# A change to a kernel

A Trainium2 kernel in raw Bass. Each change is traced through the code before it is run; then its result is given, and at the end why.

## The inputs

From the reference program:

~~~python
D_MODEL = 2048
BATCH = 1
SEQ = 256
DEPTH = 1
POOL_WIDTH = 1024
POOL_GROUPS = 4
POOL_WINDOWS = (2, 4, 8, 16)
POOL_GROUP_DIM = POOL_WIDTH // POOL_GROUPS
CONF_WIDTH = 1024
CONF_KERNEL = 31
SCONV_WIDTH = 1024
SCONV_KERNEL = 3
N_BRANCH = 3
OFF_POOL = POOL_WIDTH
OFF_CONF = OFF_POOL + 2 * CONF_WIDTH
OFF_SCONV = OFF_CONF + 3 * SCONV_WIDTH
D_IN = OFF_SCONV + N_BRANCH * D_MODEL
D_FF = 5504
FFN_KERNEL = 3
EPS = 1e-6
DEPTH_2 = 2
GRID_W = 64
CTX_LEN = 256
HD = 64
H_A = 8
D_A = H_A * HD
H_B = 12
HKV_B = 4
D_B = H_B * HD
KV_B = HKV_B * HD
H_C = 6
NOPE_C = 128
ROPE_DIM = 64
QK_C = NOPE_C + ROPE_DIM
V_C = 128
D_C = H_C * V_C
Q_LORA = 768
KV_LORA = 512
D_MIX = D_A + D_B + D_C
N_IN = 3 * D_A + D_B + 2 * KV_B + Q_LORA + KV_LORA + ROPE_DIM + D_MIX
NA_ROWS = 8
NA_COLS = 16
SW_WINDOW = 128
SW_BLOCK = 128
Q_BLOCK = 128
ROPE_BASE = 10000.0
ADA_SCALE = 0.5
NEG_INF = -1e30
_drawn_inputs = setup_inputs
def setup_inputs(seed=0):
    out = dict(first_inputs(seed))
    for name, value in second_inputs(seed + 1).items():
        if name != "x":
            out[name + "_2"] = value
    return out
def setup_inputs(seed=0):
    import zlib
    import numpy as np
    out = dict(_drawn_inputs(seed))
    spreads = {}
    factors = {'gate_b': 8.0,
     'pool_scale': 2.673,
     'conf_conv_b': 4.894,
     'conf_ln_g': 3.374,
     'conf_ln_b': 8.0,
     'ctx_2': 3.242,
     'norm_w_2': 8.0,
     'b_ada_2': 8.0,
     'qn_a_2': 8.0,
     'kn_a_2': 8.0,
     'rpb_a_2': 8.0,
     'qn_b_2': 8.0,
     'kn_b_2': 8.0,
     'sink_b_2': 8.0,
     'qa_norm_2': 8.0,
     'kva_norm_2': 8.0,
     'w_qb_2': 4.386,
     'qn_c_2': 8.0,
     'kn_c_2': 8.0}
    for name, (base, spread) in spreads.items():
        noise = np.random.default_rng([zlib.crc32(name.encode()), seed]).standard_normal(out[name].shape)
        drawn = base * np.exp(spread * noise) if base else spread * noise
        out[name] = __import__('jax').numpy.asarray(drawn.astype(out[name].dtype))
    for name, factor in factors.items():
        out[name] = (out[name] * factor).astype(out[name].dtype)
    return out
~~~

## The kernel

This version passes the check below. Parts that the changes do not touch are left out, as marked.

~~~python
from contextlib import ExitStack
import numpy as np
import concourse.bass as bass
from concourse import mybir
F32 = mybir.dt.float32
F32R = mybir.dt.float32r
ALU = mybir.AluOpType
ACT = mybir.ActivationFunctionType
AX_X = mybir.AxisListType.X
P = 128
D = 2048
S = 256
KD = D // P
EPS = 1e-6
SLOTS = 8
HI_SLOTS = 4
QW = 8 * P
BANKS = 4
# ... lines 19 to 34 left out
FF_GROUPS = FF_CH // FF_GROUP
FF_REST = FF_CH - FF_GROUPS * FF_GROUP
FF_K = 3
LAYERS = 2
HD = 64
H_A, H_B, HKV_B, H_C = 8, 12, 4, 6
QK_C = 192
# ... lines 42 to 54 left out
def weave(quarters, mods, before=0, lags=(0, 1, 2)):
# ... lines 56 to 76 left out
FFN_WEAVE = [weave([2] * 2 * FF_GROUP + [1] * KD, m, lags=(0, 3, 4)) for m in MOD_GROUPS]
REST_WEAVE = weave([2] * 2 * FF_REST + [1] * KD, [0] * (2 * FF_REST + KD))
Z_SPLIT = [(2, 6, 8), (4, 5, 7)]
# ... lines 80 to 84 left out
ROW_WEAVE = {name: weave([2] * len(m), m) for name, m in ROW_MODS.items()}
# ... lines 86 to 91 left out
Z_WEAVE = [weave([2] * Z_SPLIT[0][0], [0] * KD), weave([2] * Z_SPLIT[1][0], [0] * KD, Z_BEFORE)]
OUT_WEAVE = weave([2] * KD, MOD_OUT)
Z_MODS = [0, Z_BEFORE]
FFN_BLOCK = [sum(map(sum, MOD_GROUPS[:g])) // 8 for g in range(FF_GROUPS)]
FFN_AT = [3 * KD * g + 8 * FFN_BLOCK[g] for g in range(FF_GROUPS)]
# ... lines 97 to 119 left out
Q0, T0 = {}, {}
# ... lines 121 to 126 left out
    banks, free, last = [], [], {}
# ... lines 128 to 137 left out
BANK, FREE = _banks()
# ... lines 139 to 143 left out
def _converted():
    of = []
    for name, nq, _ in PHASES:
        own = set()
        if name == "ffn":
            own = {FFN_AT[g] + pos for g in range(FF_GROUPS) for e in FFN_WEAVE[g] for pos, _ in e["mods"]}
        elif name in ("z0", "z1"):
            l = int(name[1])
            own = {pos for e in Z_WEAVE[l] for pos, _ in e["pre"] + e["mods"]}
        elif name in ROW_WEAVE or name in ("c1", "out0"):
            own = {pos for e in ROW_WEAVE.get(name, C1_WEAVE if name == "c1" else OUT_WEAVE) for pos, _ in e["mods"]}
# ... lines 155 to 200 left out
def build(nc, stream, xT, ctxT, params, consts, natten, out):
    c_dram = nc.dram_tensor("c_dram", (2, P * KD), F32, kind="Internal").ap()
    resid = nc.dram_tensor("resid_dram", (P, KD * 2 * S), F32, kind="Internal").ap()
    KIB = 1024
# ... lines 205 to 210 left out
    def sb(name, shape, dt, where, off=0):
# ... lines 212 to 228 left out
    X = sb("X", [KD, 2 * S], F32, "x")
# ... lines 230 to 233 left out
    qkv = sb("qkv", [12, 2 * S], F32, "q")
    vtok = sb("vtok", [4, 6 * P], F32, "q", 24 * KIB)
    ckvcat = sb("ckvcat", [KV_LORA // P, 4 * S], F32R, "q", 22 * KIB)
    cqk = sb("cqk", [18, 2 * S], F32, "hcat")
# ... lines 238 to 252 left out
    kpe_sum = sb("kpe_sum", [8], F32, "small", o)[:, 0:4]; o += 8 * 4
# ... lines 254 to 287 left out
    csq = sb("csq", [4, 2 * S], F32, "q", 12 * KIB)
# ... lines 289 to 295 left out
    with ExitStack() as ctx:
        psum = ctx.enter_context(nc.psum_tensor("psum", [P, 8, 512], F32))
        def sem(name):
            return ctx.enter_context(nc.semaphore(name))
        raw_in = [sem(f"raw_in{i}") for i in range(SLOTS)]
        hi_ready = sem("hi_ready")
        lo_ready = sem("lo_ready")
        weights_used = sem("weights_used")
        psum_free = sem("psum_free")
# ... lines 305 to 331 left out
        cat_lo = sem("cat_lo")
# ... lines 333 to 366 left out
        t_ready = sem("t_ready")
        pt_ready = sem("pt_ready")
        o_ready = sem("o_ready")
        o_used = sem("o_used")
# ... lines 371 to 376 stand in the diff
        rk_ready = sem("rk_ready")
        spread_ready = sem("spread_ready")
        spread_used = sem("spread_used")
        ycat_hi = sem("ycat_hi")
# ... lines 381 to 402 left out
        ones = cv("ones")
        halves = cv("halves")
        jobs = []
        src_no = cat_no = pair_no = 0
        def job(name, srcs, n, width, scale=(), cat=(), after=None, roped=False, eps=EPS, at_=None, pairs=None):
# ... lines 408 to 419 left out
        JOBS_OF = {}
        def group(name, fill):
# ... lines 422 to 437 left out
        def running(name, acc, c, dst, pairs=None, eps=EPS):
# ... lines 439 to 445 left out
        def chunks_w(l):
            return 2 * S if l == 0 else S
        QROPE, KN, KR = 6, 9, 15
        LORA_SUMS = {"ckv": (3,), "cq": (2, 3)}
        LORA_ADDS = {"ckv": (0, 3), "cq": (3, 4)}
        LORA_BASE = {"ckv": 6, "cq": 0}
        def layer_jobs(l):
# ... lines 453 to 455 left out
            def heads(base, count, pname, width, roped):
# ... lines 457 to 480 left out
        ropes, ROPES_OF = [], {}
# ... lines 482 to 492 left out
        def projections(name, l):
            w = chunks_w(l)
            tiles_, items = [], {}
            def at_(u, *item):
                items.setdefault(u, []).append(item)
# ... lines 498 to 516 left out
            else:
                for t in range(11):
                    tiles_.append((Q0[f"c{l}"] + (C1_WEAVE if l else ROW_WEAVE["c0"])[t]["pos"], 2, 8, hcat, 0, 2 * S if t < 5 else w, qkv, t + 6 if t < 5 else t - 5))
                for t in range(12):
                    tiles_.append((Q0[f"kvb{l}"] + t, 1, 4, ckvcat, 0, 2 * S, cqk if t < 6 else qkv, KN + t if t < 6 else t - 6))
                for t in range(9):
                    tiles_.append((Q0[f"qb{l}"] + t, 1, 6, hcat, 10, w, cqk, QROPE + t // 3 if t % 3 == 0 else 2 * (t // 3) + t % 3 - 1))
                k0, v0, q0_ = 11, 17, 23
                ckv, cq = JOBS_OF[f"ckv{l}"][0], JOBS_OF[f"cq{l}"][0]
                if l == 0:
                    for m in range(4):
                        at_(m + 1, "part", ckv, m, m)
                    at_(5, "sum", ckv, 0, 1)
                    for m in range(6):
                        at_(6 + m, "part", cq, m, 5 + m)
                    at_(k0, "sum", cq, 0, 1)
                    at_(k0 + 1, "sum", cq, 1, 2)
                else:
                    at_(4, "sq", ckv, 0, 4, 3)
                    at_(5, "sum", ckv, 0, 4)
                    at_(9, "sq", cq, 0, 3, 7)
                    at_(10, "sum", cq, 0, 3)
                    at_(k0, "sq", cq, 3, 6, 10)
                    at_(k0 + 1, "sum", cq, 3, 6)
                at_(5, "fin", ckv)
                for m in range(5):
                    at_(6 + m, "cat", ckv, m)
                at_(k0 + 1, "fin", cq)
                at_(k0 + 1, "kpe")
# ... lines 546 to 590 stand in the diff
        Y_EARLY = 6
        Y_PLACE = KD - Y_EARLY
        tiles_of_c = [projections("c", l)[0] for l in range(LAYERS)]
        def copied(first, t):
            return first + t + 1 + BANKS
        pairs, PAIRS_OF = [], {}
        biases = []
        def pair_of(l, kind, c, qt):
            q0 = P * qt
            ctx_q = qt >= 2
            k0, nk = (S, S) if ctx_q else (0, 2 * S)
            nt = 2 * S // nk
            u = dict(no=len(pairs), kind=kind, c=c, nk=nk, nt=nt, k0=k0, q0=q0, bias=None, swa=None, sink=None,
                     scale=(QK_C if kind == "c" else HD) ** -0.5)
            halves_ = [slice(HD * a, HD * a + HD) for a in range(2)]
            def queries(ap):
                return [ap[:, q0 + P * t:q0 + P * t + P] for t in range(nt)]
            if kind == "a":
                u.update(qk=[[(queries(qkv[r, c, :]), qkv[r, 4 + c, k0:k0 + nk]) for r in halves_]], v=[P * c, P * c + HD],
                         nv=HD, y=X[:, c, q0:q0 + P * nt])
                if not ctx_q:
                    u["bias"] = len(biases)
                    biases.append((l, c, qt))
            elif kind == "b":
# ... lines 615 to 663 left out
        def _(sp):
# ... lines 665 to 667 left out
            def first(n):
                sp.wait_ge(weights_used, n + 1)
# ... lines 670 to 686 left out
            def load(n0, i):
                for k in range(SLOTS):
                    n = n0 + SLOTS * i + k
                    sp.wait_ge(weights_used, n + 1)
                    src = stream[n] if isinstance(n, int) else \
                        stream[bass.ds(n, 1)].rearrange("a p c -> p (a c)")
                    sp.dma_start(raw[:, k, :], src).then_inc(raw_in[k], 16)
            n = SLOTS
            while n < NQ:
# ... lines 696 to 702 left out
                else:
                    sp.wait_ge(weights_used, n + 1)
                    w = used(n, 0)
                    sp.dma_start(raw[:, n % SLOTS, 0:w], stream[n][:, 0:w]).then_inc(raw_in[n % SLOTS], 16)
# ... lines 707 to 713 left out
        def _(act):
            def hi(c, d=0):
# ... lines 716 to 719 left out
                act.wait_ge(raw_in[slot], 16 * (s // SLOTS + 1) + 16 // SLOTS * d)
                act.wait_ge(weights_used, (SQ[c - HI_SLOTS] + SLOTS if c >= HI_SLOTS else HI_SLOTS + c) + d + 1)
# ... lines 722 to 728 left out
            def squares(j, a, b):
                J = jobs[j]
                if J["name"] in SPLIT:
                    n, i = J["src0"], 2 * (split_no(j) % 2)
                    act.wait_ge(sq_used, n - (j > 0 and jobs[j - 1]["name"] in SPLIT))
                    act.activation(sq[:, i, 0:J["width"]], J["srcs"][0][0], ACT.Square)
                    act.drain()
                    act.activation(sq_hi[:, i + 1, 0:J["width"]], sq[:, i, 0:J["width"]], ACT.Copy).then_inc(sq_split, 1)
                    return
                for m in range(a, b):
# ... lines 739 to 743 left out
                    act.activation(sq[p0:p1, n % 4, 0:J["width"]], ap, ACT.Square).then_inc(sq_ready, 1)
            def lora_square(j, m):
                J = jobs[j]
                a0, adds = LORA_ADDS[J["name"]]
                src = qkv[:, LORA_BASE[J["name"]] + m, 0:J["width"]]
                if m == 0:
                    act.activation(J["srcs"][0][0], src, ACT.Square).then_inc(part_ready, 1)
                elif m <= adds:
# ... lines 752 to 754 left out
                    act.activation(sq[:, a % 2, 0:J["width"]], src, ACT.Square).then_inc(part_ready, 1)
                else:
                    act.wait_ge(part_used, a0 + adds)
                    act.wait_ge(sq_used, J["src0"] + 1)
                    act.activation(J["srcs"][1][0], src, ACT.Square).then_inc(sq_ready, 1)
# ... lines 760 to 773 left out
            def run_job(j):
                J = jobs[j]
# ... lines 776 to 841 left out
            for k in range(16):
                hi(C0["pool"] + k + AHEAD)
                if k % 2 == 1:
# ... lines 845 to 850 left out
                    act.drain().then_inc(psum_free, 1)
                    if t:
                        piece(PIECE["pooled"] + t - 1, 0, thirdcat, t - 1, 0)
            def sconv(i):
                for k in range(24):
# ... lines 856 to 860 left out
                    bank = (T0["sconv"] + k // 2) % BANKS
                    if k % 6 == 1:
                        of_tile(ACT.Copy, sig, bank, s, d, SIG["sconv"] + c, 4 * i, c0=S)
                    elif k % 2 == 1:
                        n = 2 * (4 * i + c) + (k % 6 == 5)
                        act.wait_ge(weights_used, s + d + SLOTS + 1)
                        if n >= 2:
                            act.wait_ge(sconv_added, n - 1)
                        act.activation(tmp[:, n % 2, S:2 * S], psum[:, bank, S:2 * S], ACT.Copy).then_inc(sconv_right, 1)
# ... lines 870 to 873 left out
            for k in range(2):
                hi(C0["mix"] + k + AHEAD)
                act.wait_ge(weights_used, Q0["mix"] + k + SLOTS + 1)
# ... lines 877 to 880 left out
            def branch(name, r):
                def body(i):
                    for k in range(24):
# ... lines 884 to 889 left out
                        if k % 3 == 2:
# ... lines 891 to 893 left out
                            if name != "br_c":
                                act.wait_ge(weights_used, s + d + SLOTS + 1)
# ... lines 896 to 929 left out
            def y_hi(l, g):
# ... lines 931 to 935 left out
                act.activation(hcat[:, at:at + b - a, 0:chunks_w(l)], X[:, a:b, 0:chunks_w(l)], ACT.Copy).then_inc(ycat_hi, 1)
            def col_root(l, g):
                act.wait_ge(mean_sq_ready, 6 * l + g + 1)
# ... lines 939 to 952 left out
            def ffn(weave_, c0, cb, n, g=0, at_=None, wide=None):
                for t, e in enumerate(weave_):
                    if wide is not None and 0 < t <= 2 * n:
                        ts = T0["ffn"] + 32 * wide + t - 1
                        act.wait_ge(weights_used, SQ[c0 + weave_[t - 1]["cpos"] + 1] + SLOTS + 1)
                        act.wait_ge(psum_free, BANKS + ts - 1)
                        act.activation(tmp[:, (t - 1) % 2, S:2 * S], psum[:, BANK[ts], S:2 * S], ACT.Copy).then_inc(up_right, 1)
# ... lines 960 to 1007 left out
            def projected(name, l):
                tiles_, items = projections(name, l)
                first = T0[f"{name}{l}"]
                for u, (s, nq) in enumerate(t[0:2] for t in tiles_):
# ... lines 1012 to 1017 left out
                        hi(SQ.index(s) + 1 + AHEAD)
                return items[len(tiles_):]
            def for_heads(todo, first, l):
                for it in sorted(todo, key=lambda it: it[0] not in ("sq", "part", "csq")):
# ... lines 1022 to 1038 stand in the diff
                        n = it[1]
                        act.wait_ge(vt_ready, n + 1)
                        act.activation(vtok[:, :, vts[n][1]:vts[n][1] + P],
                                       psum[:, 7, :].rearrange("p (t c) -> p t c", t=4),
                                       ACT.Copy).then_inc(vt_used, 1)
                    elif it[0] == "cat" and it[2] < len(jobs[it[1]]["cat"]):
                        cat_hi_part(jobs[it[1]], it[2])
                    elif it[0] == "sq":
                        act.wait_ge(psum_free, copied(first, it[4]))
                        squares(it[1], it[2], it[3])
# ... lines 1049 to 1054 stand in the diff
                minus, total, sink = column("minus", no), column("total", no), column("sink", no)
                act.wait_ge(max_ready, no + 1)
                if no >= 2:
                    act.wait_ge(t_ready, no - 1)
# ... lines 1059 to 1075 left out
            def gate(l, z):
                name, t = Z_TILE[l][z]
                of_tile(ACT.Tanh, tmp, BANK[T0[name] + t], SQ[C0[name] + 2 * t + 1], 0, SIG[f"z{l}"] + z, 0,
                        width=chunks_w(l), scale=0.5)
# ... lines 1080 to 1148 left out
        def _(vec):
            def fence():
                vec.drain()
# ... lines 1152 to 1162 left out
            def tile_done(s, d):
                vec.wait_ge(weights_used, s + d + SLOTS + 1)
            def axpy(dst, src, scalar):
                return vec.scalar_tensor_tensor(dst, src, scalar, dst, ALU.mult, ALU.add)
            def cat_lo_part(J, m):
# ... lines 1168 to 1176 left out
                last.then_inc(cat_lo, 1)
            def deviation(j, between=None):
                J = jobs[j]
# ... lines 1180 to 1196 left out
            def cat_chunk(j, m):
                J = jobs[j]
                if m < len(J["cat"]):
                    ap, parts, cat, k = J["cat"][m]
                    n = J["cat0"] + m
                    if m >= 2:
                        vec.wait_ge(cat_lo, n - 1)
# ... lines 1204 to 1304 left out
            for k in range(16):
                lo(C0["pool"] + k + AHEAD)
                if k % 2 == 1:
# ... lines 1308 to 1313 left out
                    shift, m, src = 1, 0, u
                    while shift < POOL_WINDOWS[t // 2]:
# ... lines 1316 to 1318 left out
                        shift, src = 2 * shift, upad[:, m, :]
# ... lines 1320 to 1327 left out
            def sconv(i):
                for k in range(24):
# ... lines 1330 to 1336 left out
                    bank = (T0["sconv"] + k // 2) % BANKS
                    if k % 6 == 1:
                        no = SIG["sconv"] + c
                        vec.wait_ge(sig_ready, no + 4 * i + 1)
                        vec.tensor_tensor(half[:, 2, :], psum[:, bank, 0:S], sig[:, no % 2, :], ALU.add).then_inc(psum_free, 1)
                        vec.drain().then_inc(sig_used, 1)
                    elif k % 2 == 1:
                        n = 2 * (4 * i + c) + (k % 6 == 5)
                        vec.wait_ge(sconv_right, n + 1)
                        vec.tensor_tensor(half[:, 3 * (n % 2), :], psum[:, bank, 0:S], tmp[:, n % 2, S:2 * S],
                                          ALU.add).then_inc(psum_free, 1)
# ... lines 1348 to 1366 left out
            for k in range(2):
                lo(C0["mix"] + k + AHEAD)
                for m in range(4):
                    t = 4 * k + m
                    vec.wait_ge(mixed_hi, t + 1)
                    vec.scalar_tensor_tensor(hcat[:, KB + t, 3 * S:4 * S], psum[:, BANK[T0["mix"] + t], 0:S],
                                             pv("pool_scale", t), hcat[:, KB + t, S:2 * S].bitcast(F32), ALU.mult,
                                             ALU.subtract).then_inc(psum_free, 1)
            vec.drain().then_inc(mixed_lo, 1)
            def branch(name):
                def body(i):
                    for k in range(24):
                        s, d = Q0[name] + k, 24 * i
                        lo(C0[name] + k + AHEAD, d)
                        if k % 3 == 1:
                            t = k // 3
                            vec.wait_ge(right_ready, SIG[name] - SIG["br_c"] + t + 8 * i + 1)
                            vec.tensor_tensor(right[:, t % 2, :], psum[:, (T0[name] + 2 * t) % BANKS, 0:S],
                                              right[:, t % 2, :], ALU.add).then_inc(psum_free, 1)
                            vec.drain().then_inc(logit_ready, 1)
                        if k % 3 == 2:
                            t = k // 3
                            no = SIG[name] + t
                            acc = pick(X, 8 * i + t, S, 2 * S)
                            product = psum[:, (T0[name] + 2 * t + 1) % BANKS, 0:S]
                            dst = acc if name == "br_c" else half[:, t % 2, :]
                            if name == "br_c":
                                tile_done(s, d)
                                vec.wait_ge(sig_ready, no + 8 * i + 1)
                                vec.tensor_tensor(dst, product, sig[:, no % 2, :], ALU.mult).then_inc(psum_free, 1)
                            else:
                                vec.wait_ge(branch_right, SIG[name] - SIG["br_a"] + t + 8 * i + 1)
                                vec.tensor_tensor(dst, product, tmp[:, 0, S:2 * S], ALU.add).then_inc(psum_free, 1)
# ... lines 1400 to 1407 left out
                            else:
                                n = PIECE["acc"] + t
                                vec.wait_ge(piece_lo, n + 8 * i + 1)
                                vec.tensor_tensor(tmp[:, n % 2, 0:S], acc, dst, ALU.add).then_inc(piece_ready, 1)
# ... lines 1412 to 1453 left out
            def y_lo(l, g):
                a, b = YCAT[g]
                w, at = chunks_w(l), (a + Y_PLACE) % KD
                vec.wait_ge(ycat_hi, len(YCAT) * l + g + 1)
                vec.tensor_tensor(hcat[:, at:at + b - a, 2 * S:2 * S + w], X[:, a:b, 0:w],
                                  hcat[:, at:at + b - a, 0:w].bitcast(F32), ALU.subtract).then_inc(ycat_lo, 1)
            def mean_squares(l, g):
# ... lines 1461 to 1482 stand in the diff
                else:
                    vec.reciprocal(st, st)
                    fence()
                    for dst, f in ((q_factor, QK_C ** -0.5), (q_minus, -QK_C ** -0.5)):
                        vec.tensor_scalar(dst[:, 2 * (g - 3):2 * (g - 3) + 2, 0:nb], st, f, None, ALU.mult)
                    fence()
            def scale_k(l, g):
                vec.wait_ge(spread_ready, 3 * l + g + 1)
                for h in range(2):
                    k, a = cqk[:, KN + 2 * g + h, :], HD * h
                    vec.scalar_tensor_tensor(k, k, qk_weight, psum[:, 7 - h, :], ALU.mult, ALU.mult)
                    kr = cqk[a:a + HD, KR + g, :]
                    last = vec.tensor_tensor(kr, kr, psum[a:a + HD, 7 - h, :], ALU.mult)
                last.then_inc(spread_used, 1)
            stage("acc_cat")
            def add_both(bank, j):
                xj = pick(X, j, 0, S)
                vec.tensor_tensor(xj, psum[:, bank, 0:S], xj, ALU.add)
                fence()
                vec.tensor_tensor(xj, psum[:, bank, S:2 * S], xj, ALU.add).then_inc(psum_free, 1)
                vec.drain().then_inc(x_tile, 1)
            def add_up(bank, j):
                xj = pick(X, j, 0, S)
                vec.tensor_tensor(xj, psum[:, bank, 0:S], xj, ALU.add).then_inc(psum_free, 1)
# ... lines 1507 to 1509 left out
            def add_halves(bank, j):
# ... lines 1511 to 1513 left out
                vec.tensor_tensor(xj, psum[:, bank, S:2 * S], xj, ALU.add).then_inc(psum_free, 1)
# ... lines 1515 to 1554 left out
            def ffn(weave_, c0, q0, t0, cb, block0, n, g=0, at_=None, wide=None):
                for t, e in enumerate(weave_):
# ... lines 1557 to 1565 left out
                    if t < 2 * n:
# ... lines 1567 to 1569 left out
                        if wide is None:
                            vec.tensor_tensor(up[:, :], psum[:, (t0 + t) % BANKS, 0:S], rst_of(JOBS_OF["norm2"][0]),
                                              ALU.mult).then_inc(psum_free, 1)
                        else:
                            vec.wait_ge(up_right, 2 * FF_GROUP * (wide - 1) + t + 1)
                            vec.tensor_tensor(up[:, :], psum[:, (t0 + t) % BANKS, 0:S], tmp[:, t % 2, S:2 * S],
                                              ALU.add).then_inc(psum_free, 1)
# ... lines 1577 to 1623 left out
            def gate0_products(name, e, out):
                for pos, a in e["mods"]:
# ... lines 1626 to 1628 left out
                    vec.wait_ge(raw_in[s % SLOTS], 16 * (s // SLOTS + 1))
# ... lines 1630 to 1636 left out
            def gate1_products(e):
                for pos, a in e["mods"]:
# ... lines 1639 to 1641 left out
                    vec.wait_ge(raw_in[s % SLOTS], 16 * (s // SLOTS + 1))
# ... lines 1643 to 1648 left out
            def square_low(j):
                w, i = jobs[j]["width"], 2 * (split_no(j) % 2)
# ... lines 1651 to 1653 left out
            def projected(name, l):
                tiles_, items = projections(name, l)
                for u, (s, nq) in enumerate(t[0:2] for t in tiles_):
# ... lines 1657 to 1667 left out
                    for_heads(items[u], l)
                    if nq == 2:
                        lo(SQ.index(s) + 1 + AHEAD)
                    w, dst, j = tiles_[u][5:8]
# ... lines 1672 to 1678 stand in the diff
                    if name == "c" and u == 26:
                        vec.drain().then_inc(c_first, 1)
                return items[len(tiles_):]
            def for_heads(todo, l):
                lows = [it[1] for it in todo if it[0] == "sqlo"]
                fins = [it for it in todo if it[0] == "fin"]
                for it in todo:
                    if it[0] == "sqlo" and not fins:
                        square_low(it[1])
                    elif it[0] == "fin":
                        deviation(it[1], between=(lambda: square_low(lows[0])) if lows else None)
                    elif it[0] == "kpe":
                        vec.tensor_tensor(qk_weight, pv("kn_cn", l), pv("qn_cn", l), ALU.mult)
                        vec.tensor_scalar(cqk[:, KR, :], qkv[:, 10, :], pv("kn_cr", l), None, ALU.mult)
                    elif it[0] == "rope":
# ... lines 1694 to 1696 left out
                        if r in ROPES_OF[f"b{l}"]:
# ... lines 1698 to 1701 left out
                            continue
# ... lines 1703 to 1769 left out
            def z_done(l, z):
# ... lines 1771 to 1773 left out
                vec.scalar_tensor_tensor(X[:, z, 0:w], tmp[:, no % 2, 0:w], 1.0, psum[:, BANK[T0[name] + t], 0:w], ALU.add,
                                         ALU.mult).then_inc(psum_free, 1)
# ... lines 1776 to 1806 left out
            for l in range(LAYERS):
# ... lines 1808 to 1876 left out
                def row_products(e):
                    for pos, a in e["mods"]:
                        s, (j, n, half_) = Q0["out0"] + pos, OUT_ROWS[a]
                        vec.wait_ge(raw_in[s % SLOTS], 16 * (s // SLOTS + 1))
                        for c in range(n):
                            part = gate_half[:, c, a // 2:a // 2 + 1]
# ... lines 1883 to 1912 left out
        def _(pe):
# ... lines 1914 to 1980 left out
            def first_two(name, ready):
                s, t, width = C0[name], T0[name], S
# ... lines 1983 to 2016 left out
            def sums(j, a, b):
                J = jobs[j]
# ... lines 2019 to 2030 left out
                for m in range(a, b):
                    _, sel, p0, p1 = J["srcs"][m]
                    n = J["src0"] + m
                    pe.wait_ge(sq_ready, n + 1)
                    src = J["srcs"][m][0] if J["at"] or added(j) else sq[p0:p1, n % 4, 0:w]
# ... lines 2036 to 2039 left out
            def cat_ready(j):
                J = jobs[j]
                pe.wait_ge(cat_lo, J["cat0"] + len(J["cat"]))
            pe.sem_inc(weights_used, SLOTS)
            HC = (hcat, 0, 2 * S, S)
            pe.wait_ge(psum_free, 1)
            for kk in range(KD):
# ... lines 2047 to 2053 left out
                if kk % 8 == 7:
                    last.then_inc(weights_used, 1)
# ... lines 2056 to 2065 left out
            for k in range(2):
                s = C0["mix"] + k
                pe.wait_ge(lo_ready, s + 1)
                for m in range(4):
                    t = 4 * k + m
                    pe.wait_ge(psum_free, FREE[T0["mix"] + t])
                    dst = psum[:, BANK[T0["mix"] + t], 0:S]
                    for c in range(2):
                        h, l_ = weight(s, P * (2 * m + c))
                        src = thirdcat[:, 2 * (t // 2) + c, :]
# ... lines 2076 to 2078 left out
                last.then_inc(weights_used, 1)
# ... lines 2080 to 2083 left out
            def branch_tile(s, ts, cat, c0, k0):
                pe.wait_ge(psum_free, FREE[ts])
# ... lines 2086 to 2091 left out
                last.then_inc(weights_used, 1)
# ... lines 2093 to 2105 left out
            def ln_at(t):
                if t == 1:
                    pe.wait_ge(conv_pool, 1)
                    pe.matmul(psum[:, 6, 0:S], ones, ln_sum[:, 0, :], start=True, stop=True).then_inc(mean_ready, 1)
                elif t == 7:
                    run_job(JOBS_OF["ln"][0])
            pe.wait_ge(piece_lo, PIECE["acc"] + 2)
# ... lines 2113 to 2117 left out
            wide_tile(C0["wo"], 0, T0["wo"], 0, S, ready=lambda q: pe.wait_ge(piece_lo, PIECE["acc"] + 8 * q + 8 + 2))
            tiles("wo", 16, 4, hcat, S, 2 * S, S, skip=1, wide=True)
            def down_tile(s, d, ts, td, nch):
                pe.wait_ge(psum_free, FREE[ts] + td)
# ... lines 2122 to 2124 left out
                last.then_inc(weights_used, 1)
            def late(q0, d, t0, td, nch, ready, halved, count):
                for first in (True, False):
                    if not first:
                        ready()
                    for t in range(count):
                        if first:
                            pe.wait_ge(psum_free, t0 + t + td + 1)
# ... lines 2133 to 2143 left out
                        if not first:
                            last.then_inc(weights_used, 1)
# ... lines 2146 to 2172 left out
            for g_ in range(FF_GROUPS):
                if g_ == 1:
                    pe.wait_ge(h2_lo, KD)
                ffn(FFN_WEAVE[g_], C0["ffn"] + FFN_C * g_, Q0["ffn"] + FFN_AT[g_], T0["ffn"] + 32 * g_,
                    FF_REST + FF_GROUP * g_, FFN_BLOCK[g_], FF_GROUP,
                    at_=JOBS_OF["hc0"][0] if g_ == FF_GROUPS - 2 else None, wide=0 < g_ < FF_GROUPS - 1, group=g_)
            def projected(name, l):
                tiles_, items = projections(name, l)
                first = T0[f"{name}{l}"]
                for u, (s, nq, nch, cat, k0, w) in enumerate(t[0:6] for t in tiles_):
# ... lines 2183 to 2186 left out
                    if name == "a" and l and u == 4:
                        ready = lambda q: pe.wait_ge(h_lo, jobs[JOBS_OF["hc1"][0]]["pair0"] + 4 * q + 4 + 2)
                    if name == "c" and u == 11:
                        cat_ready(JOBS_OF[f"ckv{l}"][0])
# ... lines 2191 to 2195 left out
                    tile(SQ.index(s), 0, first + u, 0, cat, 0, 2 * S, w, nq=nq, nch=nch, k0=k0, ready=ready,
                         rows=rows, rows_made=gate1_mods if l else gate0_mods, made=0 if l else ROWS0.get(f"{name}0", 0))
                return items[len(tiles_):]
            def for_heads(todo, first, l):
                for it in todo:
# ... lines 2201 to 2217 stand in the diff
                        pe.wait_ge(rk_ready, 3 * l + g + 1)
                        if g:
                            pe.wait_ge(spread_used, 3 * l + g)
                        else:
                            pe.wait_ge(vt_used, VTS_OF[f"c{l}"][0])
                        for h in range(2):
                            for b in range(4):
                                rk = col_stat[:, g, 4 * h + b:4 * h + b + 1].to_broadcast([P, P])
                                last = pe.transpose(psum[:, 7 - h, P * b:P * b + P], rk, cv("ident"))
                        last.then_inc(spread_ready, 1)
                    elif it[0] == "vt":
                        n, t = it[1], it[2]
                        pe.wait_ge(psum_free, copied(first, t))
# ... lines 2231 to 2294 left out
            def token_sums(j):
                J = jobs[j]
# ... lines 2297 to 2309 left out
            def last_out0(c, quarters=(0, 1), between=None):
                s, bank = C0["out0"] + OUT_WEAVE[-1]["cpos"], 5 if c else BANK[T0["out0"] + KD - 1]
                if not c:
                    pe.wait_ge(psum_free, FREE[T0["out0"] + KD - 1])
                for q in quarters:
                    pe.wait_ge(lo_ready, s + q + 1)
                    for k in range(8):
# ... lines 2317 to 2322 left out
                        if c and k == 7:
                            last.then_inc(weights_used, 1)
# ... lines 2325 to 2327 left out
            def out_chunks(l, t, a, b, rows=()):
                s, ts, w = C0[f"out{l}"] + 2 * t, T0[f"out{l}"] + t, chunks_w(l)
                dst = psum[:, BANK[ts], 0:w]
                if a == 0:
                    pe.wait_ge(psum_free, FREE[ts])
                for kk in range(a, b):
# ... lines 2334 to 2341 left out
                    if l:
                        last = wide_chunk(s + kk // 8, BANK[ts], 0, kk % 8, (kk + Y_PLACE) % KD, kk == 0, kk == KD - 1)
                        if kk % 8 == 7:
                            last.then_inc(weights_used, 1)
# ... lines 2346 to 2349 left out
                    if kk % 8 == 7:
                        last.then_inc(weights_used, 1 + (len(rows) if kk == KD - 1 else 0))
            for l in range(LAYERS):
                w = chunks_w(l)
                e = Z_WEAVE[l][0]
                if l == 0:
                    pe.wait_ge(h_lo, jobs[JOBS_OF["hc0"][0]]["pair0"] + KD // 2 + 2)
                    pe.wait_ge(psum_free, T0["z0"] + 2)
# ... lines 2358 to 2378 left out
                pe.wait_ge(psum_free, BANKS + 1 + max(t for t in q_tiles if BANK[t] in (S_BANK, S_BANK + 1)))
                for p in range(len(us) + 3):
# ... lines 2381 to 2389 left out
                    if p == 2:
                        pe.wait_ge(col_used, 6 * l + 6)
# ... lines 2392 to 2412 left out
        def _(pool):
            def piece(n, nb, cat, k, c0, loff):
                pool.wait_ge(piece_hi, n + nb + 1)
# ... lines 2416 to 2496 left out
            pool.wait_ge(weights_used, Q0["wo"] + 31 + SLOTS + 1)
# ... lines 2498 to 2518 left out
            def crow0_load(half_):
                src = c_dram[:, QW * half_:QW * half_ + QW].unsqueeze(0).to_broadcast([P, 2, QW])
                pool.dma_start(crow0[:, :, :], src).then_inc(crow0_in, 16)
            def rope(l, n):
                r = ROPES_OF[f"b{l}"][n]
# ... lines 2524 to 2530 left out
            def lora_adds(name, j):
                a0, adds = LORA_ADDS[name]
                acc, w = jobs[j]["srcs"][0][0], jobs[j]["width"]
                for m in range(1, adds + 1):
                    a = a0 + m - 1
                    pool.wait_ge(part_ready, (0 if name == "ckv" else 4) + m + 1)
# ... lines 2537 to 2542 stand in the diff
                pool.dma_start(r, X[:, :, 0:S]).then_inc(spilled, 16)
                if l == 0:
                    pool.wait_ge(c_stored, 16)
                    crow0_load(0)
                else:
                    pool.dma_start(crow1[:, :], c_dram[0].unsqueeze(0).to_broadcast([P, P * KD])).then_inc(crow1_in, 16)
                pool.wait_ge(vt_used, VTS_OF[f"a{l}"][1] + 1)
                biases_in(f"a{l}")
                for n in range(len(JOBS_OF[f"b{l}"])):
                    rope(l, n)
                if l == 0:
                    pool.wait_ge(gate0_mods, ROW_CHUNKS)
                    crow0_load(1)
                    for name in ("ckv", "cq"):
# ... lines 2557 to 2562 stand in the diff
                    pool.wait_ge(ycat_lo, len(YCAT) * l + done)
                    pool.dma_start(X[:, a:b, 0:S], r[:, a:b, :]).then_inc(resid_in[a // 8], 16)
                    if l == 0:
                        pool.dma_start(X[:, a:b, S:2 * S], ctxT[:, a:b, :]).then_inc(resid_in[a // 8], 16)
# ... lines 2567 to 2574 left out
def _quarters(w):
    k, m = w.shape
# ... lines 2577 to 2580 left out
def _stream(w):
    w_in = _quarters(w["w_in"][0])
    parts = []
    def put(a):
        parts.append(a.reshape(-1, P, QW))
# ... lines 2586 to 2615 left out
    for l in range(LAYERS):
        u = w["w_in_2"][l]
        qa, ka, va, qb, kb, vb, cq, ckv, kpe, z = np.split(
            u, [512, 1024, 1536, 2304, 2560, 2816, 3584, 4096, 4160], axis=1)
        zq = _quarters(np.concatenate([z[:, :512], _heads(z[:, 512:1280], 1), z[:, 1280:]], axis=1))
        na, nb = Z_SPLIT[l][0], sum(Z_SPLIT[l][:2])
# ... lines 2622 to 2669 left out
def _consts():
    ident = np.eye(P)
    ones = np.ones((P, P))
    halves = np.kron(np.eye(2), np.ones((HD, HD)))
# ... lines 2674 to 2719 left out
~~~

## The check

Each version is built for the chip and then run in the instruction-level simulator with its race detector on. The run must end, and the outputs must be finite and agree with the reference within bounds. A version can fail by a data race, a semaphore race, a deadlock, NaN or inf, wrong values, a read of memory that it has not written, or a refusal by the build. The simulator fills memory that was never written with NaN and refuses most reads of bytes that still belong to an earlier tile. The race detector takes semaphore waits and drains, with what follows from them, as order. Queue order serves between TensorE's matmuls and transposes, except in the row-tile case below; on another engine it does not order a compute instruction's write after an earlier compute instruction's read, whatever the distance. It also counts as data races, when nothing orders them, two engines on one PSUM bank and 32-partition quadrant, reads included; two matmuls from different row tiles of one tiling mode into one bank and quadrant; and two Pool instructions in which different Q7 cores both read or both write the same 16 partitions, the cores being counted from each operand's start partition. A wait on an engine's compute instruction covers its earlier compute instructions. Most reads of SBUF or PSUM bytes last written under another tensor's name are refused, padding included.

## Change 1, to the kernel above

~~~diff
--- before.py
+++ after.py
@@ -371,6 +371,8 @@
         bias_in = [sem(f"bias_in{i}") for i in range(BIASES)]
         csq_ready = sem("csq_ready")
         csq_used = sem("csq_used")
+        csq_rope = sem("csq_rope")
+        csq_folded = sem("csq_folded")
         col_used = sem("col_used")
         mean_sq_ready = sem("mean_sq_ready")
         root_ready = sem("root_ready")
@@ -546,45 +548,32 @@
                 at_(k0 + 1, "rope", ROPES_OF[f"kpe{l}"][0])
                 for m in range(7):
                     at_(k0 + 3 + m, "cat", cq, m)
-                n0 = CSQS * l
-                at_(k0, "csq", n0)
-                at_(k0 + 3, "col", n0)
-                for h in range(H_C):
-                    at_(k0 + 1 + h, "csq", n0 + 1 + h)
-                    at_(k0 + 3 + h, "col", n0 + 1 + h)
+                at_(k0, "csq", 0, "kpe")
+                at_(k0 + 3, "col", 0, "kpe")
+                for g in range(3):
+                    for h in range(2):
+                        at_(k0 + 1 + 2 * g + h, "csq", g, h)
+                    at_(k0 + 4 + 2 * g, "col", g, "heads")
                 for g in range(3):
                     at_(k0 + 4 + 2 * g, "kfin", g)
                     at_(k0 + 6 + 2 * g, "spread", g)
                 for n, v in enumerate(VTS_OF[f"c{l}"]):
                     at_(q0_ + n, "vt", v, v0 + n)
-                for i in range(9):
-                    at_(q0_ + i + 1, "csq", n0 + 7 + i)
-                    at_(q0_ + i + 2, "col", n0 + 7 + i)
-                    if i % 3 == 0:
-                        at_(q0_ + i + 1, "rope", ROPES_OF[f"qc{l}"][i // 3])
-                    if i % 3 == 2:
-                        at_(q0_ + i + 2, "qfin", i // 3)
+                for t in range(3):
+                    late_ = int(t < 2)
+                    for n, part in enumerate(("rope", 0, 1)):
+                        at_(q0_ + 3 * t + n + 1, "csq", 3 + t, part)
+                    at_(q0_ + 3 * t + 1, "rope", ROPES_OF[f"qc{l}"][t])
+                    at_(q0_ + 3 * t + 4 + late_, "col", 3 + t, "heads")
+                    at_(q0_ + 3 * t + 4 + late_, "qfin", t)
             order = ("sum", "kpe", "fin", "rope", "vt", "cat", "col", "kfin", "spread", "qfin", "sq", "part", "csq", "sqlo")
             for u in items:
                 items[u].sort(key=lambda it: order.index(it[0]))
             steps = max(len(tiles_), max(items) + 1)
             return tiles_, [items.get(u, []) for u in range(steps)]
-        CSQS = 16
-        csqs = []
-        for l in range(LAYERS):
-            w_ = chunks_w(l)
-            csqs.append(dict(l=l, src=qkv[:, 10, :], sel=halves[:, 0:1], col=24, width=2 * S, group=0, tile=4, psum=False))
-            for h in range(H_C):
-                csqs.append(dict(l=l, src=cqk[:, KN + h, :], sel=ones[:, 0:1], col=4 * (h % 2), width=2 * S, group=h // 2,
-                                 tile=11 + h, psum=False))
-            for i in range(9):
-                t, m = i // 3, i % 3
-                if m == 0:
-                    csqs.append(dict(l=l, src=psum[:, BANK[T0[f"qb{l}"] + i], 0:w_], sel=halves[:, 0::HD],
-                                     col=40, width=w_, group=3 + t, tile=23 + i, psum=True))
-                else:
-                    csqs.append(dict(l=l, src=cqk[:, 2 * t + m - 1, 0:w_], sel=ones[:, 0:1], col=32 + 4 * (m - 1), width=w_,
-                                     group=3 + t, tile=23 + i, psum=False))
+        CSQS, CSQ_PAIRS = 7, 6
+        def csq_width(l, p):
+            return 2 * S if p < 3 else chunks_w(l)
         def col_bank(group):
             return 5 - group % 2
         YCAT = [(0, 2), (2, 4), (4, 6), (6, 10), (10, 12), (12, 14), (14, 16)]
@@ -1022,17 +1011,7 @@
                     if it[0] == "fin":
                         root(it[1])
                     elif it[0] == "csq":
-                        n, C = it[1], csqs[it[1]]
-                        if n == CSQS * l:
-                            ckv = jobs[JOBS_OF[f"ckv{l}"][0]]
-                            act.wait_ge(cat_lo, ckv["cat0"] + len(ckv["cat"]))
-                        if C["psum"]:
-                            act.wait_ge(weights_used, tiles_of_c[l][C["tile"]][0] + SLOTS + 1)
-                        else:
-                            act.wait_ge(psum_free, copied(first, C["tile"]))
-                        if n >= 4:
-                            act.wait_ge(csq_used, n - 3)
-                        act.activation(csq[:, n % 4, 0:C["width"]], C["src"], ACT.Square).then_inc(csq_ready, 1)
+                        head_squares(l, it[1], it[2], first)
                     elif it[0] in ("kfin", "qfin"):
                         col_root(l, it[1] + (3 if it[0] == "qfin" else 0))
                     elif it[0] == "vt":
@@ -1049,6 +1028,30 @@
                     elif it[0] == "part":
                         act.wait_ge(psum_free, copied(first, it[3]))
                         lora_square(it[1], it[2])
+            def head_squares(l, p, part, first):
+                w = csq_width(l, p)
+                if part == "kpe":
+                    ckv = jobs[JOBS_OF[f"ckv{l}"][0]]
+                    act.wait_ge(cat_lo, ckv["cat0"] + len(ckv["cat"]))
+                    act.wait_ge(psum_free, copied(first, 4))
+                    act.activation(csq[:, 3, :], qkv[:, 10, :], ACT.Square).then_inc(csq_ready, 1)
+                elif part == "rope":
+                    tile_ = 23 + 3 * (p - 3)
+                    act.wait_ge(weights_used, tiles_of_c[l][tile_][0] + SLOTS + 1)
+                    act.wait_ge(csq_used, CSQS * l + (1 if p == 3 else p + 1))
+                    act.activation(csq[:, 3, 0:w], psum[:, BANK[first + tile_], 0:w], ACT.Square).then_inc(csq_rope, 1)
+                else:
+                    src = cqk[:, KN + 2 * p + part if p < 3 else 2 * (p - 3) + part, 0:w]
+                    act.wait_ge(psum_free, copied(first, 11 + 2 * p + part if p < 3 else 24 + 3 * (p - 3) + part))
+                    if part == 0 and (p >= 2 or l):
+                        act.wait_ge(csq_used, CSQS * l + (p if p >= 2 else 0))
+                    if part == 0 and (p or l):
+                        act.wait_ge(csq_folded, CSQ_PAIRS * l + p)
+                    a, b = HD * part, HD * (1 - part)
+                    act.activation(csq[a:a + HD, p % 2, 0:w], src[a:a + HD], ACT.Square)
+                    last = act.activation(csq[a:a + HD, 2, 0:w], src[b:b + HD], ACT.Square)
+                    if part == 1:
+                        last.then_inc(csq_ready, 1)
             def probabilities(no):
                 u = pairs[no]
                 nk, nt, qt = u["nk"], u["nt"], u["q0"] // P
@@ -1461,22 +1464,19 @@
                 n, bank = 6 * l + g, col_bank(g)
                 nb = 4 if g < 3 else chunks_w(l) // P
                 st = col_stat[:, g, :].rearrange("p (h b) -> p h b", h=2)[:, :, 0:nb]
-                heads = range(1 + 2 * g, 3 + 2 * g) if g < 3 else range(7 + 3 * (g - 3), 10 + 3 * (g - 3))
-                vec.wait_ge(csq_used, CSQS * l + heads[-1] + 1)
+                vec.wait_ge(csq_used, CSQS * l + g + 2)
+                own = psum[:, bank, 0:8] if g < 3 else psum[:, bank, 32:40]
+                own = own.rearrange("p (h b) -> p h b", h=2)[:, :, 0:nb]
                 if g == 0:
                     vec.tensor_copy(kpe_sum, psum[:, bank, 24:28])
                     fence()
                 if g < 3:
-                    own, other = psum[:, bank, 0:8], kpe_sum.unsqueeze(1).to_broadcast([P, 2, 4])
+                    vec.tensor_tensor(st, own, kpe_sum.unsqueeze(1).to_broadcast([P, 2, 4]), ALU.add).then_inc(col_used, 1)
+                    fence()
+                    vec.tensor_scalar(st, st, 1.0 / QK_C, EPS, ALU.mult, ALU.add).then_inc(mean_sq_ready, 1)
                 else:
-                    own, other = psum[:, bank, 32:40], psum[:, bank, 40:48].rearrange("p (h b) -> p h b", h=2)[:, :, 0:nb]
-                    vec.tensor_copy(st, other)
-                    fence()
-                    other = st
-                own = own.rearrange("p (h b) -> p h b", h=2)[:, :, 0:nb]
-                vec.tensor_tensor(st, own, other, ALU.add).then_inc(col_used, 1)
-                fence()
-                vec.tensor_scalar(st, st, 1.0 / QK_C, EPS, ALU.mult, ALU.add).then_inc(mean_sq_ready, 1)
+                    vec.tensor_scalar(st, own, 1.0 / QK_C, EPS, ALU.mult, ALU.add).then_inc(mean_sq_ready, 1)
+                    vec.drain().then_inc(col_used, 1)
                 vec.wait_ge(root_ready, n + 1)
                 if g < 3:
                     vec.reciprocal(st, st).then_inc(rk_ready, 1)
@@ -1672,7 +1672,7 @@
                     tile_done(s + nq - 1, 0)
                     ps = psum[:, BANK[T0[f"{name}{l}"] + u], 0:w]
                     if name == "c" and u >= 23 and (u - 23) % 3 == 0:
-                        vec.wait_ge(csq_ready, CSQS * l + 7 + u - 23 + 1)
+                        vec.wait_ge(csq_rope, 3 * l + (u - 23) // 3 + 1)
                         vec.tensor_scalar(dst[:, j, 0:w], ps, pv("qn_cr", l), None, ALU.mult).then_inc(psum_free, 1)
                     else:
                         vec.tensor_copy(dst[:, j, 0:w], ps).then_inc(psum_free, 1)
@@ -2201,17 +2201,24 @@
                     if it[0] == "sum":
                         sums(it[1], it[2], it[3])
                     elif it[0] == "col":
-                        n, C = it[1], csqs[it[1]]
-                        g = 6 * l + C["group"]
-                        pe.wait_ge(csq_ready, n + 1)
-                        if n == CSQS * l:
+                        p, heads_ = it[1], halves[:, 0::HD]
+                        if it[2] == "kpe":
+                            pe.wait_ge(csq_ready, CSQS * l + 1)
                             pe.wait_ge(stat_ready, JOBS_OF[f"cq{l}"][0] + 1)
-                        if C["group"] >= 2:
-                            pe.wait_ge(col_used, g - 1)
-                        for b in range(C["width"] // P):
-                            a = C["col"] + b
-                            last = pe.matmul(psum[:, col_bank(C["group"]), a:a + 4 * C["sel"].shape[-1]:4],
-                                             csq[:, n % 4, P * b:P * b + P], C["sel"], start=True, stop=True)
+                            for b in range(4):
+                                last = pe.matmul(psum[:, col_bank(0), 24 + b:25 + b], csq[:, 3, P * b:P * b + P], halves[:, 0:1],
+                                                 start=True, stop=True)
+                            last.then_inc(csq_used, 1)
+                            continue
+                        pe.wait_ge(csq_folded, CSQ_PAIRS * l + p + 1)
+                        if p >= 2:
+                            pe.wait_ge(col_used, 6 * l + p - 1)
+                        for b in range(csq_width(l, p) // P):
+                            a = b if p < 3 else 32 + b
+                            dst = psum[:, col_bank(p), a:a + 8:4]
+                            last = pe.matmul(dst, csq[:, p % 2, P * b:P * b + P], heads_, start=True, stop=p < 3)
+                            if p >= 3:
+                                last = pe.matmul(dst, csq[:, 3, P * b:P * b + P], heads_, start=False, stop=True)
                         last.then_inc(csq_used, 1)
                     elif it[0] == "spread":
                         g = it[1]
@@ -2537,6 +2544,11 @@
                     pool.tensor_tensor(acc, acc, sq[:, a % 2, 0:w], ALU.add)
                     pool.drain().then_inc(part_used, 1)
                 pool.drain().then_inc(sq_ready, 1)
+            def head_folds(l):
+                for p in range(CSQ_PAIRS):
+                    w = csq_width(l, p)
+                    pool.wait_ge(csq_ready, CSQS * l + p + 2)
+                    pool.tensor_tensor(csq[:, p % 2, 0:w], csq[:, p % 2, 0:w], csq[:, 2, 0:w], ALU.add).then_inc(csq_folded, 1)
             for l in range(LAYERS):
                 r = resid.rearrange("p (k t) -> p k t", k=KD)[:, :, 0:S]
                 pool.wait_ge(vector_stage, STAGE["out0" if l else "x_ffn"])
@@ -2557,6 +2569,8 @@
                         lora_adds(name, JOBS_OF[f"{name}0"][0])
                     pool.wait_ge(gate0_mods, 2 * ROW_CHUNKS)
                     pool.dma_start(crow_ctx[:, :], c_dram[1].unsqueeze(0).to_broadcast([P, P * KD])).then_inc(crow_in, 16)
+                head_folds(l)
+                if l == 0:
                     pool.wait_ge(vt_used, VTS_OF["c0"][-1] + 1)
                     pool.dma_start(crow[:, :], c_dram[0].unsqueeze(0).to_broadcast([P, P * KD])).then_inc(crow_in, 16)
                 for a, b, done in ((0, 8, 4), (8, KD, len(YCAT))):
~~~

### Trace

1. Hunks, in order.
- New semaphores `csq_rope`, `csq_folded`.
- Item schedule of phase c: `csq` items are now one kpe, pair parts and rope parts. `col` is one per pair, plus kpe. `late_` shifts `col` and `qfin` for t = 0, 1. `CSQS` is 7, `CSQ_PAIRS` 6, and the `csqs` table goes.
- ScalarE: `head_squares` replaces the inline code. It writes csq slots 0/1 (pair), 2 (swapped half), 3 (kpe or rope).
- VectorE `mean_squares`: waits `csq_used` 7l+g+2, reads bank 5 or 4, increments `col_used`.
- VectorE copy of tiles 23, 26, 29 waits `csq_rope`.
- TensorE `col`: two-column matmuls, accumulating slot 3 for p >= 3.
- Pool: `head_folds` adds slot 2 into slot p%2, placed before the last crow load.

2. Arithmetic. For part 0, `csq[0:64, p % 2]` holds head 0 channels 0..63 squared and slot 2 holds its channels 64..127. For part 1, rows 64..127 hold head 1's own half and its swapped half. The fold gives one 64-row block per head, and `halves[:, 0::HD]` selects the two blocks into columns a and a+4. `own` as (h b) with b = 4 reads those columns: 0..7 for k, 32..39 for q. The rope tile holds two heads in two blocks, so the `start=False` matmul adds matching sums onto columns whose bits the `start=True` matmul just set. Values are right.

3. Counts per layer: `csq_ready` is kpe 1, pair p at p+2, total 7. `csq_used` is the same. `csq_folded` is 6 and `csq_rope` 3. Pool waits `CSQS * l + p + 2`, TensorE waits folded p+1, VectorE waits used g+2. All agree.

4. Is slot reuse ordered? For pair p >= 2 the wait is `csq_used` p, which is pair p-2's matmul. Slot 2 is guarded by `csq_folded` p, the fold of p-1. At l = 1 the waits are 7 and 6, the totals of layer 0. Slot 3 at p = 3 waits used >= 1 (kpe read); at p = 4 used >= 5 (pair 3); at p = 5 used >= 6 (pair 4). At l = 1 the kpe write waits `cat_lo` from VectorE, whose layer-0 `mean_squares(5)` waited `csq_used` 7. No race here.

5. Are the names in region q respected? csq starts at 12 KiB and spans 8 KiB, which is qkv rows 6..9, the ckv rows. The kpe item waits `cat_lo` for ckv before slot 3, and all later squares follow it on ScalarE. Every csq range read is first written at the same width by `head_squares`. Closed.

6. Operand legality. The shifted squares read partitions 64..127 and write 0..63, or the reverse. Both are quadrant starts and both tensors are SBUF. The Pool add uses SBUF only, all operands from partition 0, so each Q7 core stays on its own 16 partitions. Closed.

7. PSUM banks 4 and 5. Pair p >= 2 waits `col_used` 6l+p-1, VectorE's read for p-2. For g >= 3 the increment sits on `vec.drain()` after the `tensor_scalar` reading `own`. For g < 3 it sits on the `tensor_tensor` reading the bank. Closed.

8. Progress in the k part, k0 = 11. Pair 0 squares run at u = 12, 13 and its `col` at 15. Pair 1 squares run at 14, 15 and `col` at 17. Pair 2 part 0 at u = 16 waits used >= 2, met by TensorE's item at 15. No later item is needed.

9. Progress in the q part, q0_ = 23.
- t = 0: rope square at u = 24, parts at 25 and 26, `col` 3 at 23 + 0 + 4 + 1 = 28.
- t = 1: rope square at 23 + 3 + 1 = 27, p = 4.
- t = 2: rope square at 30, p = 5; `col` 4 at 31.
The rope square of p = 4 runs `act.wait_ge(csq_used, CSQS * l + (1 if p == 3 else p + 1))`, so used >= 5 at l = 0. The fifth increment is the `col` of pair 3, listed at TensorE's u = 28. ScalarE's item of u = 27 thus waits on TensorE's item of u = 28. Can TensorE reach it?

10. VectorE's copy of tile 26 waits `csq_rope` 2, so it stands too. TensorE's tile 27 does not need tile 26's bank with four banks in rotation. Its weights depend on `AHEAD`, not printed; suppose they are ready. What remains are the items placed before `col` at u = 28.

11. vt items: `at_(q0_ + n, "vt", v, v0 + n)`. The v tiles are 17..22, six of them, matching the 6·P columns of `vtok`, so vt 4 is at u = 27 and vt 5 at u = 28. The list order is "vt" before "col", and TensorE runs `for it in todo`. So TensorE issues vt 5 before `col` 3.

12. vt 5 writes PSUM bank 7, the bank ScalarE empties with `psum[:, 7, :]` ... `.then_inc(vt_used, 1)`. TensorE must wait for vt 4's copy before overwriting it; the tail of the vt branch is left out, but without such a wait the passing kernel would have had a bank race.

13. Where is ScalarE's vt 4 copy? At u = 27 ScalarE uses `sorted(todo, key=lambda it: it[0] not in ("sq", "part", "csq"))`, so the rope square of p = 4 comes first and vt 4 after it. The cycle:
- ScalarE: rope square p = 4 waits `csq_used` 5; vt 4's copy is queued behind it.
- TensorE: vt 5 waits for vt 4's copy; `col` 3, which gives `csq_used` 5, is queued behind it.
Neither can move. The cycle uses only each engine's own list order, so it does not depend on where `for_heads` is called inside a tile's step. Before the change, the square at u = 27 was n = 10 and waited used >= 7, met by a `col` at u = 19.

14. Rope p = 5 at u = 30 needs `col` 4 at u = 31. No vt items are left there, so that place alone has no such cycle.

15. Pool placement. `head_folds(0)` follows `gate0_mods` 2·ROW_CHUNKS. Whether all those rows are made before pair 0's fold is needed lies in omitted lines; the finding above does not need it.

16. Weighing: data, slots, counts and banks hold up. The shifted `col` of pair 3 makes a circular wait between ScalarE and TensorE in layer 0, on every schedule, with only the omitted bank-7 wait inferred. The forecast is a hang in phase c of layer 0.

Verdict before the run: it deadlocks (chance of passing: 10 in 100).

### Result

The version deadlocked.

~~~text
DeadlockException: Deadlock detected!
simulate(): machine quiescent with 18 timeline(s) still parked — deadlock:
  Core 0: ACT waits for PE, PE waits for ACT.
  The program has branches, so an instruction said to be still to come may never run.
  Core 0: ACT is stuck at I-4615 (Activation, kernel.py:1042): csq_used (Sem184) is 4 and must be >= 5. PE I-27633 (Matmult, kernel.py:2221) wou
~~~

## Trying a fix

Step 13 found this cycle. ACT's activation at line 1042 is the rope square of pair 4, with `csq_used` at 4 and 5 needed; PE's matmul at line 2221 is in `col` 3, placed one step too late by `late_`, which also shifts `col` 4.

~~~diff
--- before.py
+++ after.py
@@ -561,10 +561,9 @@
                     at_(q0_ + n, "vt", v, v0 + n)
                 for t in range(3):
-                    late_ = int(t < 2)
                     for n, part in enumerate(("rope", 0, 1)):
                         at_(q0_ + 3 * t + n + 1, "csq", 3 + t, part)
                     at_(q0_ + 3 * t + 1, "rope", ROPES_OF[f"qc{l}"][t])
-                    at_(q0_ + 3 * t + 4 + late_, "col", 3 + t, "heads")
-                    at_(q0_ + 3 * t + 4 + late_, "qfin", t)
+                    at_(q0_ + 3 * t + 4, "col", 3 + t, "heads")
+                    at_(q0_ + 3 * t + 4, "qfin", t)
             order = ("sum", "kpe", "fin", "rope", "vt", "cat", "col", "kfin", "spread", "qfin", "sq", "part", "csq", "sqlo")
             for u in items:
~~~

`col` 3 moves to u = 27, behind only vt 4, whose bank ACT empties at u = 26. Its fold needs squares of u = 25 and 26, so `csq_used` reaches 5. `col` 4 moves to 30, and `qfin` returns to 27, 30 and 33, as before the change. Counts stay. The risks are a left-out wait in a rope item before `col`, which the ACT and PE cycle makes unlikely, and a race that the hang hid. Chance of passing: 82 in 100.

The patched version passed the check.

The check ran the patched version to its end without a hang or a race; no chip run was made. The patch cures the fault. It gives up the spare step between pair 3's or 4's last square and its `col`, the room that `late_` gave the Pool fold. Moving `col` 4 was not tested alone.

## Why change 1 failed

A wait cannot be met by an increment queued behind what that wait blocks; this comes from the code and the message. The Trainium skill's page on debugging hangs lists unsatisfiable semaphore waits as a cause, so a chip would hang too (not run). Before the change, four csq slots in rotation let a square wait for the `col` four items earlier, which stood at an earlier step in both lists.

The trace in hindsight. The forecast was right. Steps 9 and 13 decided it. The message bears out ACT's wait for `csq_used` 5, its supplier in `col` 3, and that PE waits for ACT; it does not name vt 5. Step 12 rested on the left-out tail of the vt branch, and step 10 supposed that weights were ready because `AHEAD` is not printed; TensorE's exact wait stays open. Step 15 left the Pool placement open; the patched version keeps that placement and runs through. The place in step 14 was not reached by the failing run, and the patched version moves that `col` too, so no run shows whether it could have stayed.

To carry over. When a change merges work items and delays the one that releases a buffer slot, compare for each slot wait the step of the waiter with the step of its supplier, using each engine's own sort order. Where the supplier is at the same step or a later one, look for anything ahead of it that needs work queued behind the waiter.
